# A change to a kernel

A Trainium2 kernel in Tile. Each change is traced through the code before it is run; then its result is given, and at the end why.

## The reference

~~~python
import jax, jax.numpy as jnp
from jax import lax
import numpy as np
D_MODEL = 1024
BATCH = 1
SEQ = 1024
DEPTH = 2
HEAD_DIM = 64
N_HEADS = D_MODEL // HEAD_DIM
INNER = N_HEADS * HEAD_DIM
ROT_DIM = HEAD_DIM // 4
ROPE_THETA = 500000.0
DSWA_GROUPS = ((128, 1), (512, 4), (2048, 16))
N_GROUPS = len(DSWA_GROUPS)
BLOCK = 128
N_MIXERS = 2
EPS = 1e-6
FOX_IN = 4 * INNER + N_HEADS
DSW_IN = 3 * N_GROUPS * INNER + INNER
kernel_name = "fox_dilated_swa_gated_hybrid"
def rms_norm(x, g):
    xf = x.astype(jnp.float32)
    y = xf * lax.rsqrt(jnp.mean(xf * xf, axis=-1, keepdims=True) + EPS) * g.astype(jnp.float32)
    return y.astype(x.dtype)
def rotary_tables(positions):
    inv_freq = ROPE_THETA ** (-jnp.arange(0, ROT_DIM, 2, dtype=jnp.float32) / ROT_DIM)
    ang = positions.astype(jnp.float32)[..., None] * inv_freq
    return jnp.cos(ang), jnp.sin(ang)
def apply_partial_rotary(t, cos, sin):
    half = ROT_DIM // 2
    c = cos[:, :, None, None, :].astype(t.dtype)
    s = sin[:, :, None, None, :].astype(t.dtype)
    t1, t2, rest = t[..., :half], t[..., half:ROT_DIM], t[..., ROT_DIM:]
    return jnp.concatenate([t1 * c - t2 * s, t2 * c + t1 * s, rest], axis=-1)
def fox_attention(q, k, v, c):
    B, S, H, dh = q.shape
    nq = S // BLOCK
    scale = dh ** -0.5
    qb = q.reshape(B, nq, BLOCK, H, dh).transpose(1, 0, 2, 3, 4)
    cb = c.reshape(B, nq, BLOCK, H).transpose(1, 0, 3, 2)
    c_k = c.transpose(0, 2, 1)
    key_pos = jnp.arange(S)
    def one_block(args):
        qi, ci, bi = args
        s = jnp.einsum('bqhd,bkhd->bhqk', qi, k).astype(jnp.float32) * scale
        s = s + ci[..., None] - c_k[:, :, None, :]
        q_pos = bi * BLOCK + jnp.arange(BLOCK)
        mask = key_pos[None, :] <= q_pos[:, None]
        s = jnp.where(mask, s, -jnp.inf)
        p = jax.nn.softmax(s, axis=-1).astype(v.dtype)
        return jnp.einsum('bhqk,bkhd->bqhd', p, v)
    o = lax.map(one_block, (qb, cb, jnp.arange(nq)))
    return o.transpose(1, 0, 2, 3, 4).reshape(B, S, H, dh)
def fox_mixer(h, w_in, b_f, q_g, k_g):
    B, S, _ = h.shape
    proj = h @ w_in
    q = rms_norm(proj[..., :INNER].reshape(B, S, N_HEADS, HEAD_DIM), q_g)
    k = rms_norm(proj[..., INNER:2 * INNER].reshape(B, S, N_HEADS, HEAD_DIM), k_g)
    v = proj[..., 2 * INNER:3 * INNER].reshape(B, S, N_HEADS, HEAD_DIM)
    gate = proj[..., 3 * INNER:4 * INNER]
    f_logit = proj[..., 4 * INNER:].astype(jnp.float32) + b_f.astype(jnp.float32)
    c = jnp.cumsum(jax.nn.log_sigmoid(f_logit), axis=1)
    o = fox_attention(q, k, v, c)
    return o.reshape(B, S, INNER), gate
def _band(t):
    prev = jnp.concatenate([jnp.zeros_like(t[:, :1]), t[:, :-1]], axis=1)
    return jnp.concatenate([prev, t], axis=2)
def dilated_window_attention(q, k, v, window, dilation):
    B, S, H, dh = q.shape
    r = dilation
    L = S // r
    n_back = window // r
    nb = -(-L // BLOCK)
    Lp = nb * BLOCK
    scale = dh ** -0.5
    def to_blocks(t):
        t = t.reshape(B, L, r, H, dh).transpose(0, 2, 1, 3, 4).reshape(B * r, L, H, dh)
        t = jnp.pad(t, ((0, 0), (0, Lp - L), (0, 0), (0, 0)))
        return t.reshape(B * r, nb, BLOCK, H, dh)
    qb, kb, vb = to_blocks(q), to_blocks(k), to_blocks(v)
    s = jnp.einsum('znqhd,znkhd->znhqk', qb, _band(kb)).astype(jnp.float32) * scale
    q_idx = jnp.arange(nb)[:, None] * BLOCK + jnp.arange(BLOCK)[None, :]
    k_idx = jnp.arange(nb)[:, None] * BLOCK - BLOCK + jnp.arange(2 * BLOCK)[None, :]
    dist = q_idx[:, :, None] - k_idx[:, None, :]
    mask = (dist >= 0) & (dist <= n_back) & (k_idx[:, None, :] >= 0)
    s = jnp.where(mask[None, :, None], s, -jnp.inf)
    lse = jax.nn.logsumexp(s, axis=-1)
    p = jnp.exp(s - lse[..., None]).astype(v.dtype)
    o = jnp.einsum('znhqk,znkhd->znqhd', p, _band(vb))
    o = o.reshape(B * r, Lp, H, dh)[:, :L]
    o = o.reshape(B, r, L, H, dh).transpose(0, 2, 1, 3, 4).reshape(B, S, H, dh)
    lse = lse.transpose(0, 1, 3, 2).reshape(B * r, Lp, H)[:, :L]
    lse = lse.reshape(B, r, L, H).transpose(0, 2, 1, 3).reshape(B, S, H)
    return o, lse
def dsw_mixer(h, cos, sin, w_in, q_g, k_g):
    B, S, _ = h.shape
    proj = h @ w_in
    qkv = proj[..., :3 * N_GROUPS * INNER].reshape(B, S, 3, N_GROUPS, N_HEADS, HEAD_DIM)
    gate = proj[..., 3 * N_GROUPS * INNER:]
    q = apply_partial_rotary(rms_norm(qkv[:, :, 0], q_g[:, None, :]), cos, sin)
    k = apply_partial_rotary(rms_norm(qkv[:, :, 1], k_g[:, None, :]), cos, sin)
    v = qkv[:, :, 2]
    outs, lses = [], []
    for g, (window, dilation) in enumerate(DSWA_GROUPS):
        o_g, lse_g = dilated_window_attention(q[:, :, g], k[:, :, g], v[:, :, g], window, dilation)
        outs.append(o_g)
        lses.append(lse_g)
    wts = jax.nn.softmax(jnp.stack(lses, axis=0), axis=0).astype(v.dtype)
    o = jnp.einsum('gbsh,gbshd->bshd', wts, jnp.stack(outs, axis=0))
    return o.reshape(B, S, INNER), gate
def setup_inputs(seed: int = 0) -> dict:
    key = jax.random.key(seed)
    ks = jax.random.split(key, 13)
    n_fox = (DEPTH + 1) // N_MIXERS
    n_dsw = DEPTH // N_MIXERS
    f32 = jnp.float32
    x = jax.random.normal(ks[0], (BATCH, SEQ, D_MODEL), f32)
    offset = jax.random.randint(ks[1], (BATCH, 1), 0, 4096, dtype=jnp.int32)
    positions = offset + jnp.arange(SEQ, dtype=jnp.int32)[None, :]
    norm_g = 1.0 + 0.02 * jax.random.normal(ks[2], (DEPTH, D_MODEL), f32)
    fox_w_in = jax.random.normal(ks[3], (n_fox, D_MODEL, FOX_IN), f32) * D_MODEL ** -0.5
    fox_b_f = jax.random.uniform(ks[4], (n_fox, N_HEADS), f32, minval=1.0, maxval=4.0)
    fox_q_norm = 1.0 + 0.02 * jax.random.normal(ks[5], (n_fox, HEAD_DIM), f32)
    fox_k_norm = 1.0 + 0.02 * jax.random.normal(ks[6], (n_fox, HEAD_DIM), f32)
    fox_w_out = jax.random.normal(ks[7], (n_fox, INNER, D_MODEL), f32) * (2 * INNER) ** -0.5
    dsw_w_in = jax.random.normal(ks[8], (n_dsw, D_MODEL, DSW_IN), f32) * D_MODEL ** -0.5
    dsw_q_norm = 1.0 + 0.02 * jax.random.normal(ks[9], (n_dsw, N_GROUPS, HEAD_DIM), f32)
    dsw_k_norm = 1.0 + 0.02 * jax.random.normal(ks[10], (n_dsw, N_GROUPS, HEAD_DIM), f32)
    dsw_w_out = jax.random.normal(ks[11], (n_dsw, INNER, D_MODEL), f32) * (2 * INNER) ** -0.5
    return {"x": x, "positions": positions, "norm_g": norm_g,
            "fox_w_in": fox_w_in, "fox_b_f": fox_b_f, "fox_q_norm": fox_q_norm,
            "fox_k_norm": fox_k_norm, "fox_w_out": fox_w_out,
            "dsw_w_in": dsw_w_in, "dsw_q_norm": dsw_q_norm, "dsw_k_norm": dsw_k_norm,
            "dsw_w_out": dsw_w_out}
def reference(x, positions, norm_g, fox_w_in, fox_b_f, fox_q_norm, fox_k_norm, fox_w_out,
              dsw_w_in, dsw_q_norm, dsw_k_norm, dsw_w_out):
    cos, sin = rotary_tables(positions)
    for i in range(DEPTH):
        j = i // N_MIXERS
        h = rms_norm(x, norm_g[i])
        if i % N_MIXERS == 0:
            o, gate = fox_mixer(h, fox_w_in[j], fox_b_f[j], fox_q_norm[j], fox_k_norm[j])
            w_out = fox_w_out[j]
        else:
            o, gate = dsw_mixer(h, cos, sin, dsw_w_in[j], dsw_q_norm[j], dsw_k_norm[j])
            w_out = dsw_w_out[j]
        x = x + (o * jax.nn.silu(gate)) @ w_out
    return x
_drawn_inputs = setup_inputs
def setup_inputs(seed=0):
    import zlib
    import numpy as np
    out = dict(_drawn_inputs(seed))
    spreads = {}
    factors = {'norm_g': 8.0, 'fox_q_norm': 8.0, 'fox_k_norm': 8.0, 'dsw_q_norm': 8.0, 'dsw_k_norm': 8.0}
    for name, (base, spread) in spreads.items():
        noise = np.random.default_rng([zlib.crc32(name.encode()), seed]).standard_normal(out[name].shape)
        drawn = base * np.exp(spread * noise) if base else spread * noise
        out[name] = __import__('jax').numpy.asarray(drawn.astype(out[name].dtype))
    for name, factor in factors.items():
        out[name] = (out[name] * factor).astype(out[name].dtype)
    return out
~~~

## The kernel

This version passes the check below. Parts that the changes do not touch are left out, as marked.

~~~python
import heapq
from contextlib import ExitStack
import numpy as np
import concourse.bass as bass
import concourse.tile as tile
from concourse import mybir
from concourse.masks import make_identity
from concourse._compat import with_exitstack
F32 = mybir.dt.float32
F32R = mybir.dt.float32r
F16 = mybir.dt.float16
BF16 = mybir.dt.bfloat16
I32 = mybir.dt.int32
# ... lines 14 to 18 left out
P = 128
D = 1024
S = 1024
KT = D // P
NT = S // P
NH = 16
HD = 64
NHP = NH // 2
# ... lines 27 to 30 left out
NEG = -1.0e30
BIG = 3.0e38
CB = 2
PARTS = ((0, 384), (384, 256), (640, 384))
N2 = 2 * CB
# ... lines 36 to 47 left out
class Flow:
    def __init__(self):
        self.now = self.seq = 0
        self.heap = []
    def at(self, slot, fn):
        heapq.heappush(self.heap, (slot, self.seq, fn))
        self.seq += 1
    def tick(self):
        self.now += 1
        while self.heap and self.heap[0][0] <= self.now:
# ... lines 58 to 62 left out
def trunk(ctx, tc, ins, out, cfg):
    nc = tc.nc
    if cfg["pin"]:
# ... lines 66 to 70 left out
    def pool(name, bufs, space=None):
        if space is None:
            return ctx.enter_context(tc.tile_pool(name=name, bufs=bufs))
        return ctx.enter_context(tc.tile_pool(name=name, bufs=bufs, space=space))
    const = pool("const", 1)
    w_p = pool("w", 1)
    sb = pool("sb", 2)
    sm = pool("sm", 4)
# ... lines 79 to 82 left out
    flow = Flow()
    layer = {}
    def next_layer(bufs):
        if layer:
            layer["cm"].__exit__(None, None, None)
        layer["bufs"] = bufs
        layer["cm"] = tc.tile_pool(name="layer", bufs=1)
        layer["pool"] = layer["cm"].__enter__()
    def lay(shape, dtype, name, tag):
        return layer["pool"].tile(shape, dtype, name=name, tag=tag, bufs=layer["bufs"][tag])
    next_layer(cfg["l1"])
    y_d = dram.tile([S, D], F32, name="y_d")
    x1_d = dram.tile([S, D], F32, name="x1_d")
    c_d = dram.tile([NH, S], F32, name="c_d")
    gs_d = dram.tile([S, D], F32, name="gs_d")
    xn_d = dram.tile([S, D], F32, name="xn_d")
    og_d = dram.tile([2, NHP, S, 132], F32, name="og_d")
    ident = const.tile([P, P], F32, name="ident")
    make_identity(nc, ident)
    band = const.tile([P, 2 * P], F32, name="band")
    nc.gpsimd.memset(band, 0.0)
    nc.gpsimd.affine_select(band, band, [[-1, 2 * P]], ALU.is_ge, NEG, base=P, channel_multiplier=1)
    nc.gpsimd.affine_select(band, band, [[1, 2 * P]], ALU.is_ge, NEG, base=0, channel_multiplier=-1)
    tri = band[:, P:]
    ident_b = const.tile([P, P], BF16, name="ident_b")
# ... lines 108 to 119 stand in the diff
    sg = const.tile([P, 4], F32, name="sg")
    isg = const.tile([P, 4], F32, name="isg")
    ek = const.tile([P, 4], F32, name="ek")
    iek = const.tile([P, 4], F32, name="iek")
    def pow2_floor(dst, src):
        nc.vector.tensor_single_scalar(dst.bitcast(I32), src.bitcast(I32), 0x7F800000, ALU.bitwise_and)
    def gain_tables():
        gb = lay([P, 4, 2, HD], F32, name="gb", tag="ga")
        nc.sync.dma_start(gb, gains.partition_broadcast(P))
        nc.vector.scalar_tensor_tensor(gr[:, :, 1], gb[:, :, 0], HD ** -0.5, gb[:, :, 1], ALU.mult, ALU.mult)
        nc.vector.memset(gr[:, :, 0], 1.0)
        nc.vector.tensor_reduce(ek, gb[:, :, 1, :ROT], AX.X, ALU.max, apply_absolute_value=True)
# ... lines 132 to 134 left out
        for g in range(1, 4):
            nc.vector.tensor_scalar(gr[:, g, 1, :ROT], gb[:, g, 0, :ROT], ek[:, g : g + 1], HD ** -0.5, ALU.mult, ALU.mult)
            nc.vector.tensor_scalar(gr[:, g, 0, :ROT], gb[:, g, 1, :ROT], iek[:, g : g + 1], None, ALU.mult)
# ... lines 138 to 141 left out
        for g in range(4):
            nc.vector.tensor_scalar(gr[:, g, 1], gr[:, g, 1], isg[:, g : g + 1], None, ALU.mult)
            nc.vector.tensor_scalar(gr[:, g, 0], gr[:, g, 0], sg[:, g : g + 1], None, ALU.mult)
    cs = const.tile([P, 24, ROT], F32, name="cs")
    sn = const.tile([P, 24, ROT], F32, name="sn")
    def rotary_tables():
        half = ROT // 2
        pi = sm.tile([P, 24], I32, name="rt_pi", bufs=1)
        nc.sync.dma_start(pi, pos)
        pf = sm.tile([P, 24], F32, name="rt_pf", bufs=1)
        nc.vector.tensor_copy(pf, pi)
        rt = lay([P, 5, 24, half], F32, name="rt", tag="ph")
        ang, hi, rnd, acc, tmp = (rt[:, i] for i in range(5))
        lo = ang
        for j in range(half):
            f = float(np.float32(THETA) ** np.float32(-(2.0 * j) / ROT))
            nc.vector.tensor_scalar(ang[:, :, j], pf, f, None, ALU.mult)
# ... lines 159 to 169 left out
        nc.vector.tensor_scalar(acc, lo, c2 + c3, None, ALU.mult)
# ... lines 171 to 194 left out
    class Weights:
# ... lines 196 to 235 left out
        def ahead(self):
            s0 = flow.now
# ... lines 238 to 246 left out
    def project(w, cols, last=None):
        n = w.n
        ps = under["ps"] = ps_pj.tile([P, 512], F32, name="pj", tag="pj")
# ... lines 250 to 258 left out
    def transpose_rows(row, k0, n, t, own=False):
        pt = ps_o.tile([P, 512], F32, name="pt", tag="o") if own else ps_pj.tile([P, 512], F32, name="pt", tag="pj")
        for j in range(n):
            nc.tensor.transpose(pt[:, j * P : (j + 1) * P], row[:, j * P : (j + 1) * P], ident)
        pv = pt[:, : n * P].rearrange("p (k s) -> p k s", k=n)
        dh = xh[:, k0 : k0 + n, t * P : (t + 1) * P]
        nc.scalar.copy(dh, pv)
        nc.vector.tensor_sub(xl[:, k0 : k0 + n, t * P : (t + 1) * P], pv, dh.bitcast(F32))
# ... lines 267 to 287 left out
    def load_gbc(layer):
# ... lines 289 to 293 left out
        nc.vector.tensor_scalar(gmax2[:, layer : layer + 1], gmax2[:, layer : layer + 1], 2.0 * D, None, ALU.mult)
        return gbc
    def heads_begin():
        u = sb.tile([P, 2, 4, HD], F32, name="u", tag="u", bufs=cfg["ub"])
        sq = sb.tile([P, 2, 4 * HD], F32, name="sq", tag="sq", bufs=cfg["qb"])
        return u, sq, {}
    def heads_tile(ps, gi, t, hd, vt, vs):
        u, sq = hd[:2]
        nc.vector.tensor_mul(
            u[:, t % 2].rearrange("p (a b) d -> p a b d", a=2),
            ps[:, : 4 * HD].rearrange("p (a b d) -> p a b d", a=2, b=2),
            gr[:, gi].unsqueeze(2).broadcast_to([P, 2, 2, HD]),
        )
        nc.scalar.activation(sq[:, t % 2], ps[:, : 4 * HD], AF.Square)
        if t % 2:
            with tc.high_priority(cfg["ph_"]):
                heads_sums(ps, gi, t - 1, hd)
        pv = ps[:, 256:384].rearrange("p (e d) -> p e d", e=2)
        nc.scalar.activation(vt[:, t, :, HD : 2 * HD], pv, AF.Copy, scale=vs)
        nc.vector.scalar_tensor_tensor(vt[:, t, :, :HD], pv, vs, vt[:, t, :, HD : 2 * HD], ALU.mult, ALU.subtract)
    def heads_sums(ps, gi, t, hd):
        sq, w = hd[1:]
        w["ss"], w["a"], w["y"] = (ps[:, 384 + 8 * i : 392 + 8 * i].rearrange("p (i b) -> p i b", i=2) for i in range(3))
        nc.vector.tensor_reduce(w["ss"], sq.rearrange("p i (b d) -> p i b d", d=HD), AX.X, ALU.add)
        v = w["v"] = sm.tile([P, 2, 4], F32, name="rs_v", tag="rs_v4")
        if gi > 0:
            nc.vector.tensor_scalar(v, w["ss"], 1.0 / HD, EPS, ALU.mult, ALU.add)
        else:
            nc.vector.scalar_tensor_tensor(v, w["ss"], 1.0 / HD, rx[:, 2, t : t + 2].unsqueeze(2).broadcast_to([P, 2, 4]), ALU.mult, ALU.add)
    def heads_pair(gi, t, hd):
        u, sq, w = hd
        if gi > 0:
            half = ROT // 2
            ti = (gi - 1) * NT + t
            c = cs[:, ti : ti + 2].unsqueeze(2)
            s = sn[:, ti : ti + 2].unsqueeze(2)
            ra = sm.tile([P, 2, 4, ROT], F32, name="ra", tag="ra", bufs=2)
            rb = sm.tile([P, 2, 4, ROT], F32, name="rb", tag="rb", bufs=2)
            nc.gpsimd.tensor_mul(ra, u[:, :, :, :ROT], c.broadcast_to([P, 2, 4, ROT]))
            nc.gpsimd.tensor_mul(rb[:, :, :, :half], u[:, :, :, half:ROT], s[:, :, :, :half].broadcast_to([P, 2, 4, half]))
            nc.gpsimd.tensor_mul(rb[:, :, :, half:], u[:, :, :, :half], s[:, :, :, half:].broadcast_to([P, 2, 4, half]))
            nc.gpsimd.tensor_add(u[:, :, :, :ROT], ra, rb)
        v, a, y = w["v"], w["a"], w["y"]
        r = sm.tile([P, 2, 4], F32, name="rs_y", tag="rs_y4")
        nc.scalar.activation(r, v, AF.Ln)
        nc.scalar.activation(r, r, AF.Exp, scale=-0.5)
        nc.scalar.activation(a, r, AF.Square)
        nc.vector.scalar_tensor_tensor(a, a, -0.5, v, ALU.mult, ALU.mult)
        nc.vector.scalar_tensor_tensor(y, a, 1.5, r, ALU.add, ALU.mult)
        hl = sb.tile([P, 2, 6, 2, HD], F16, name="hl", tag="hl", bufs=cfg["hb"])
        nc.vector.tensor_mul(u, u, y.unsqueeze(3).broadcast_to([P, 2, 4, HD]))
        nc.scalar.copy(hl[:, :, :4, 0], u)
        nc.gpsimd.tensor_sub(hl[:, :, :4, 1], u, hl[:, :, :4, 0])
        nc.vector.tensor_copy(hl[:, :, 4:], hl[:, :, 2:4, ::-1])
        qk_t = lay([P, 12, P], F16, name="qk_t", tag="qk_t")
        nc.sync.dma_start_transpose(qk_t, hl.rearrange("p i a b d -> p (i a b d)"))
        return qk_t.rearrange("p (i a) s -> p i a s", i=2)
    def key_runs(look):
        runs = []
        for j in look:
            if runs and j % 2 and runs[-1][0] == j - 1:
                runs[-1][1] = 2
            else:
                runs.append([j, 1])
        return runs
    def scores(s, qk, i, e, keys, more):
        c0 = 0
        for kk, j, cnt in keys:
            for h, blk in enumerate((2 + e, 4 + e)):
                nc.tensor.matmul(
                    s[:, c0 : c0 + cnt * P].rearrange("p (c s) -> p c s", c=cnt),
                    qk[:, i, blk],
                    kk[:, j : j + cnt, e],
                    start=(h == 0),
                    stop=(h == 1 and not more),
                    skip_group_check=True,
# ... lines 370 to 376 stand in the diff
        for h, (c0, n) in enumerate(PARTS):
            w2 = part(src, h + 1).ahead() if h < 2 else nxt().ahead()
            for t in range(NT):
                if h == 0 and before is not None:
                    before(t)
                pg = project(w, tile_cols(0, t))
                if w.n > n:
                    after(t, pg[:, n : w.n])
                ps = pg[:, :n]
                e = sb.tile([P, n], F32, name="ge", tag="n2k", bufs=cfg["nb"])
                nc.vector.tensor_scalar(e, ps, -1.0 if rows is None else rows[:, 1, t : t + 1], 44.0, ALU.mult, ALU.min)
# ... lines 388 to 390 left out
                if rows is None:
                    nc.vector.tensor_mul(e, e, ps)
                else:
                    nc.vector.scalar_tensor_tensor(e, e, rows[:, 0, t : t + 1], ps, ALU.mult, ALU.mult)
                nc.sync.dma_start(gs_d[t * P : (t + 1) * P, c0 : c0 + n], e)
            w = w2
        return w
    def p_transpose(ne, nk, exps, splits):
        ph = lay([P, ne, 2, nk], F16, name="ph", tag="ph")
        pt = lay([P, ne * 2 * nk // P, P], F16, name="ptt", tag="ptt")
        for p, acc in exps:
            nc.scalar.activation(p, p, AF.Exp, bias=acc, scale=-1.0)
        for e, cols, p, pool_l in splits:
            if cfg["ph"]:
                nc.scalar.copy(ph[:, e, 0, cols], p)
            else:
                nc.vector.tensor_copy(ph[:, e, 0, cols], p)
            (nc.gpsimd if pool_l else nc.vector).tensor_sub(ph[:, e, 1, cols], p, ph[:, e, 0, cols])
        nc.sync.dma_start_transpose(pt, ph.rearrange("p e a k -> p (e a k)"))
        return pt.rearrange("p (e a k) s -> p e a k s", a=2, e=ne)
    def pv(o, e, blocks, vt):
        n = len(blocks)
        for b, (hi, lo, j) in enumerate(blocks):
            nc.tensor.matmul(o[:, e, :], hi, vt[:, j, e, HD:], start=(b == 0), stop=False, skip_group_check=True)
            nc.tensor.matmul(o[:, e, :HD], hi, vt[:, j, e, :HD], start=False, stop=False, skip_group_check=True)
            nc.tensor.matmul(o[:, e, :], lo, vt[:, j, e, HD:], start=False, stop=(b == n - 1), skip_group_check=True)
    exp_tables()
    gt = const.tile([P, KT], F32, name="gt")
    nc.sync.dma_start(gt, ins["norm_gt"])
    rx = const.tile([P, 3, NT], F32, name="rx")
# ... lines 421 to 425 left out
    def split_xt(t):
        for h, xt in enumerate(xts.pop(t)):
            xv = xt.rearrange("p (k s) -> p k s", k=4)
            (nc.gpsimd if cfg["xm"] >> h & 1 else nc.vector).tensor_mul(xv, xv, gt[:, 4 * h : 4 * h + 4].unsqueeze(2).broadcast_to([P, 4, P]))
# ... lines 430 to 432 left out
    def row_factor(t):
# ... lines 434 to 436 left out
        sq = lay([P, 512], F32, name="nsq", tag="ptt")
        ss = sm.tile([P, 2], F32, name="nss", tag="nss")
        for h in range(2):
            nc.scalar.activation(sq, xr[h], AF.Square, accum_out=ss[:, h : h + 1])
        v = sm.tile([P, 3], F32, name="nv", tag="nv")
        nc.vector.tensor_add(v[:, 0:1], ss[:, 0:1], ss[:, 1:2])
        nc.vector.tensor_scalar(v[:, 0:1], v[:, 0:1], 1.0 / D, EPS, ALU.mult, ALU.add)
        nc.vector.tensor_scalar(rx[:, 2, t : t + 1], v[:, 0:1], EPS, None, ALU.mult)
        inv_sqrt(rx[:, 0, t : t + 1], v[:, 0:1], 1, v[:, 2:3])
        nc.vector.tensor_scalar(rx[:, 1, t : t + 1], rx[:, 0, t : t + 1], -1.0, None, ALU.mult)
# ... lines 447 to 456 left out
    def x_ready(t):
        if t + 2 < NT:
            load_xt(t + 2)
            split_xt(t + 2)
        if t + 1 < NT:
            row_factor(t + 1)
        if t == 1:
            load_gbc(0)
        if t == 3:
# ... lines 466 to 477 stand in the diff
        nc.vector.tensor_scalar(zt, zt, -1.0, 0.0, ALU.mult, ALU.max)
        nc.vector.tensor_add(zt, zt, a)
        flow.at(flow.now + 6, forget_sums)
    def forget_sums():
        one = sb.tile([NH, 512], F32, name="one", tag="n2k", bufs=cfg["nb"])
        nc.vector.memset(one, 1.0)
        c = lay([NH, S], F32, name="fc", tag="ph")
        for h in range(2):
            pz = ps_s.tile([P, 512], F32, name="pz", tag="s")
            for j in range(4):
                nc.tensor.transpose(pz[:NH, j * P : (j + 1) * P], zt[:, 4 * h + j], ident)
            nc.vector.tensor_tensor_scan(c[:, h * 512 : (h + 1) * 512], one, pz[:NH], c[:, 511:512] if h else 0.0, ALU.mult, ALU.add)
        nc.sync.dma_start(c_d, c)
    def urgent(fn, key, slot):
        def go():
            if cfg[key]:
                with tc.high_priority(cfg[key]):
                    fn()
            else:
# ... lines 497 to 508 stand in the diff
        both = len(pieces) == 1
        accs = {}
        ptl = {}
# ... lines 512 to 517 stand in the diff
            if t < 2:
                if e == 0:
                    st["p"] = lay([P, 2, nk], F32, name="p", tag="p")
                p = st["p"][:, e]
            else:
                p = lay([P, b - a], F32, name="p", tag="p")
            ps[e].append(p)
            s = ps_s.tile([P, 512], F32, name="s", tag="s")
            runs = [(kts[j // 2], j % 2, n) for j, n in key_runs(range(a // P, b // P))]
            scores(s, kts[t // 2], t % 2, e, runs, b < nk)
            if b == nk:
                nc.tensor.matmul(s[:, t * P - a : b - a], ident_b, tri_b, start=False, stop=True, skip_group_check=True)
            acc = st["acc"][:, c : c + 1]
            nc.vector.tensor_tensor_reduce(p, s[:, : b - a], bcs[hp, e, a // 512][:, : b - a], -1.0, accs[e], ALU.add, ALU.min, acc)
            accs[e] = acc
            pl = (cfg["pl"] & 1, cfg["pl"] >> 1 & 1)
            if c < len(pieces) - 1 or both and e == 0:
                return
            if both:
                exps = [(ps[i][0], accs[i]) for i in range(2)]
                if t < 2:
                    splits = [(slice(0, 2), slice(0, nk), st["p"], pl[1])]
                else:
                    splits = [(i, slice(0, nk), ps[i][0], pl[i]) for i in range(2)]
                pt = p_transpose(2, nk, exps, splits)
                for i in range(2):
                    ptl[i] = [(pt[:, i, 0, j], pt[:, i, 1, j], j) for j in range(t + 1)]
            else:
                exps = [(p, accs[e]) for p in ps[e]]
                splits = [(0, slice(*pieces[i]), ps[e][i], pl[i]) for i in range(2)]
                pt = p_transpose(1, nk, exps, splits)
                ptl[e] = [(pt[:, 0, 0, j], pt[:, 0, 1, j], j) for j in range(t + 1)]
        def values(e):
            if e == 0:
                st["o"] = ps_o.tile([P, 2, HD + 1], F32, name="o", tag="o")
            pv(st["o"], e, ptl[e], vt)
            if e == 1:
                finish()
        def finish():
            o = st["o"]
            rec = sm.tile([P, 2], F32, name="rec", tag="rec")
# ... lines 559 to 565 stand in the diff
                nc.sync.dma_start(y_d[t * P : (t + 1) * P, hp * P : (hp + 1) * P], y)
# ... lines 567 to 580 stand in the diff
            transpose_rows(y, KT - 1, 1, t)
            turned.add(t)
        flow.at(s, go)
    def fox_weights(hp):
        return Weights(w_fox[hp], 384, slice(256, 384), 0)
    w = gates(w_fgate, w, lambda: fox_weights(0), x_ready, forget_logits, rx)
    for hp in range(NHP):
        w2 = (fox_weights(hp + 1) if hp + 1 < NHP else part(w_fo, 0)).ahead()
# ... lines 589 to 605 stand in the diff
            heads_tile(ps, 0, t, hd, vt, vsr[:, t : t + 1])
            if t % 2:
# ... lines 608 to 614 stand in the diff
    for h, (c0, n) in enumerate(PARTS):
        w2 = (part(w_fo, h + 1) if h < 2 else part(w_gate, 0)).ahead()
        if h == 1:
            gbc2 = load_gbc(1)
            rotary_tables()
        for t in range(NT):
            rows = slice(t * P, (t + 1) * P)
            xr = sb.tile([P, n], F32, name="xr", tag="n2k", bufs=cfg["nb"])
            nc.sync.dma_start(xr, x[rows, c0 : c0 + n])
            if h == 2:
# ... lines 625 to 627 left out
            ps = project(w, tile_cols(0, t), t)
            if h < 2:
                xo = sb.tile([P, n], F32, name="xo", tag="n2k", bufs=cfg["nb"])
                nc.vector.tensor_add(xo, ps[:, :n], xr)
                nc.sync.dma_start(x1_d[rows, c0 : c0 + n], xo)
            else:
                nc.vector.tensor_add(xf[1][:, c0 - 512 :], ps[:, :n], xr)
                nc.sync.dma_start(x1_d[rows, c0:], xf[1][:, c0 - 512 :])
                xn = norm_rows(xf, gbc2)
                for i in range(2):
                    nc.sync.dma_start(xn_d[rows, i * 512 : (i + 1) * 512], xn[i])
                    flow.at(flow.now + cfg["lx"] + i, lambda xn=xn, i=i, t=t: transpose_half(xn[i], i, t))
        w = w2
    turned.clear()
    order = [(hp, 0) for hp in range(NHP)] + [(hp, g) for hp in range(NHP) for g in (2, 1)]
    def dsw_weights(ci):
        hp, g = order[ci]
        return Weights(w_dsw[g, hp], 384, slice(256, 384), 1)
# ... lines 646 to 655 stand in the diff
            look.append([t0 + i - 1, t0 + i] if b > 0 else [t0 + i])
            at.append(at[i] + 2 * len(look[i]) * P)
        n = at[2]
        st = {}
        def score():
            st["p"] = lay([P, n], F32, name="p", tag="p")
            st["dst"] = get()
            ss = [ps_s.tile([P, 512], F32, name="s2", tag="s") for e in range(2)]
            for i in range(2):
                js = range(t0 + i + 1 - len(look[i]), t0 + i + 1)
                keys = [(qks[1 + j // 2 - t0 // 2], j % 2, c) for j, c in key_runs(js)]
                for e in range(2):
                    scores(ss[i][:, 2 * e * P :], qks[1], i, e, keys, False)
            for i in range(2):
                acc = st["dst"][:, i, :, 65]
                nb = len(look[i])
                nk = nb * P
                p = st["p"][:, at[i] : at[i + 1]].rearrange("p (e k) -> p e k", e=2)
                m = mask if mask is not None else (band if nb > 1 else tri)
                for e in range(2):
                    nc.vector.tensor_tensor_reduce(p[:, e], ss[i][:, 2 * e * P : 2 * e * P + nk], m, -1.0, BIG, ALU.add, ALU.min, acc[:, e : e + 1])
                    nc.scalar.activation(p[:, e], p[:, e], AF.Exp, bias=acc[:, e : e + 1], scale=-1.0)
            ph = lay([P, 2, n], F16, name="ph", tag="ph")
            pt = st["pt"] = lay([P, 2, n // P, P], F16, name="ptt", tag="ptt")
            nc.scalar.copy(ph[:, 0], st["p"])
            nc.gpsimd.tensor_sub(ph[:, 1], st["p"], ph[:, 0])
            nc.sync.dma_start_transpose(pt.rearrange("p a k s -> p (a k) s"), ph.rearrange("p a k -> p (a k)"))
        def values():
            pt, dst = st["pt"], st["dst"]
            ob = ps_o.tile([P, 512], F32, name="ob", tag="o")
            o = ob[:, : N2 * (HD + 1)].rearrange("p (i e d) -> p i e d", i=2, e=2)
            for i in range(2):
                nb = len(look[i])
                for e in range(2):
                    k = at[i] // P + e * nb
                    pv(o[:, i], e, [(pt[:, 0, k + x], pt[:, 1, k + x], j) for x, j in enumerate(look[i])], vt)
            done(dst, ob)
        urgent(score, "ps", flow.now + LSD)
        urgent(values, "pv", flow.now + LSD + LPD)
    def weigh(cmb):
        av = cmb[0].rearrange("p g t e d -> p g (t e) d")
        nm = av[:, :, :, 65]
        mm = sm.tile([P, N2], F32, name="mm", tag="mm")
        nc.vector.tensor_reduce(mm, nm.rearrange("p g n -> p n g"), AX.X, ALU.min)
        wt = cmb[2] = sm.tile([P, 3, N2], F32, name="wt", tag="wt")
        nc.gpsimd.tensor_sub(wt, mm.unsqueeze(1).broadcast_to([P, 3, N2]), nm)
        nc.scalar.activation(wt, wt, AF.Exp)
        ag = av[:, 1:, :, : HD + 1]
        nc.gpsimd.tensor_mul(ag, ag, wt[:, 1:].unsqueeze(3).broadcast_to([P, 2, N2, HD + 1]))
        nc.gpsimd.tensor_add(ag[:, 0], ag[:, 0], ag[:, 1])
    def combine(hp, t, cmb, ob):
        gv = cmb[1].rearrange("p t (e d) -> p (t e) d", e=2)
        o = ob[:, : N2 * (HD + 1)].rearrange("p (n d) -> p n d", n=N2)
        nc.vector.tensor_mul(o, o, cmb[2][:, 0].unsqueeze(2).broadcast_to([P, N2, HD + 1]))
        nc.vector.tensor_add(o, o, cmb[0][:, 1, :, :, : HD + 1].rearrange("p t e d -> p (t e) d"))
        den = sm.tile([P, N2], F32, name="den", tag="den")
        nc.vector.reciprocal(den, o[:, :, HD])
# ... lines 713 to 719 stand in the diff
                turn_last(y2.rearrange("p (t e) d -> p t (e d)", e=2)[:, i], t0 + i, flow.now + 3 + i)
        else:
            nc.sync.dma_start(
                pair_rows(y_d[:, hp * P : (hp + 1) * P], t),
                y2.rearrange("p (t e) d -> p t (e d)", e=2),
            )
    def pair_rows(v, t):
# ... lines 727 to 733 stand in the diff
                pair_rows(og_d[gg, hp], t),
            )
        nc.sync.dma_start(cmb[1], pair_rows(gs_d[:, hp * P : (hp + 1) * P], t))
    def reload_x(t):
        xt = rows2("x2")
        for h in range(2):
            nc.sync.dma_start(xt[h], xn_d[tile_rows(1, t), h * 512 : (h + 1) * 512])
            flow.at(flow.now + 5 + h, lambda h=h: transpose_half(xt[h], h, t, True))
    for ci, (hp, g) in enumerate(order):
        w2 = (dsw_weights(ci + 1) if ci + 1 < len(order) else part(w_do, 0)).ahead()
        vt = v_tile(w.vs)
        qks = [None]
        for t in range(NT):
            if ci == NHP - 1:
                reload_x(t)
            ps = project(w, tile_cols(g, t))
            LSD, LPD = cfg["lsd"][max(0, ci - len(order) + 3)]
            if t % 2 == 0:
                hd = heads_begin()
            heads_tile(ps, g + 1, t, hd, vt, w.vs)
            if t % 2 == 0:
                continue
            t0 = t - 1
            with tc.high_priority(cfg["ph_"]):
                qks = [qks[-1], heads_pair(g + 1, t0, hd)]
            if g != 1:
                def done(og, ob, g=g, hp=hp, t0=t0):
                    nc.scalar.copy(og[:, :, :, : HD + 1], ob[:, : N2 * (HD + 1)].rearrange("p (i e d) -> p i e d", i=2, e=2))
                    rows = og_d[g // 2, hp].rearrange("(i p) d -> i p d" if g == 0 else "(p i) d -> i p d", p=P)
                    nc.sync.dma_start(rows[t0 : t0 + 2].rearrange("i p d -> p i d"), og.rearrange("p i e d -> p i (e d)"))
                    written.update(((hp, g, t0), (hp, g, t0 + 1)))
                dsw_pair(g, t0, qks, vt, done, lambda: lay([P, 2, 2, 66], F32, name="og", tag="og"), LSD, LPD)
            else:
                cmb = {}
                def get(cmb=cmb):
                    cmb[0] = lay([P, 3, CB, 2, 66], F32, name="cmb", tag="cmb")
                    return cmb[0][:, 0]
                def done(dst, ob, hp=hp, t=t, cmb=cmb):
                    if hp == NHP - 1:
                        combine(hp, t, cmb, ob)
                    else:
                        flow.at(flow.now + 1, lambda: combine(hp, t, cmb, ob))
                dsw_pair(g, t0, qks, vt, done, get, LSD, LPD)
                flow.at(flow.now + LSD + 2, lambda hp=hp, t0=t0, cmb=cmb: load_cmb(hp, t0, cmb))
                flow.at(flow.now + LSD + LPD - 5, lambda cmb=cmb: weigh(cmb))
                if hp == NHP - 1:
                    for i in range(2):
                        turn_y(t0 + i, 1, [(flow.now + a + 2 * i, flow.now + b + 2 * i) for a, b in cfg["ty2"]])
        w = w2
    for h, (c0, n) in enumerate(PARTS):
        w2 = part(w_do, h + 1).ahead() if h < 2 else None
        for t in range(NT):
            rows = tile_rows(1, t)
            xr = sb.tile([P, n], F32, name="xr", tag="n2k", bufs=cfg["nb"])
            nc.sync.dma_start(xr, x1_d[rows, c0 : c0 + n])
            ps = project(w, tile_cols(0, t), t)
            nc.vector.tensor_add(xr, ps[:, :n], xr)
            nc.sync.dma_start(out[rows, c0 : c0 + n], xr)
# ... lines 792 to 798 stand in the diff
    wi = a["fox_w_in"][0]
    wd = a["dsw_w_in"][0]
    def parts(w):
        w = w.reshape(KT, P, D).transpose(1, 0, 2)
        return [c(w[:, :, c0 : c0 + n]) for c0, n in PARTS]
    r = {}
    r["x"] = c(a["x"][0])
    ps = a["positions"][0]
    cols = [ps[tile_rows(g, t)] for g in range(3) for t in range(NT)]
    r["xt"] = c(r["x"].reshape(NT, P, KT, P).transpose(0, 3, 2, 1))
# ... lines 809 to 814 left out
    r["gains"] = c(np.stack(gl).reshape(4, 2, HD))
    r["b_f"] = c(a["fox_b_f"][0])
    r["w_fox"] = c(wi[:, : 3 * D].reshape(KT, P, 3, NHP, P)[:, :, (1, 0, 2)].transpose(3, 1, 0, 2, 4).reshape(NHP, P, KT, 384))
# ... lines 818 to 820 left out
    r["w_fgate1"] = c(np.concatenate([r["w_fgate1"], wi[:, 4 * D :].reshape(KT, P, NH).transpose(1, 0, 2)], axis=2))
    r["w_dsw"] = c(wd[:, : 9 * D].reshape(KT, P, 3, 3, NHP, P)[:, :, (1, 0, 2)].transpose(3, 4, 1, 0, 2, 5).reshape(3, NHP, P, KT, 384))
    return r
def kernel(**inputs):
# ... lines 825 to 833 left out
    with tile.TileContext(nc, schedule_with_timeline_sim=True) as tc:
        trunk(tc, ins, out, CFG)
    r = _run(nc, [feed], core_ids=[0])
    return r.results[0]["out_0"].reshape(1, S, D)
~~~

## The check

Each version is built for the chip and then run in the instruction-level simulator with its race detector on. The run must end, and the outputs must be finite and agree with the reference within bounds. A version can fail by a data race, a semaphore race, a deadlock, NaN or inf, wrong values, a read of memory that it has not written, or a refusal by the build. The simulator fills memory that was never written with NaN and refuses most reads of bytes that still belong to an earlier tile. Tile gives a tile its slot at its first write; tiles of one tag take their slots in the order in which the code first writes them, while other ready work may be reordered; a deadlock over slots is found when the kernel is built.

## Change 1, to the kernel above

~~~diff
--- before.py
+++ after.py
@@ -108,12 +108,6 @@
     nc.vector.tensor_copy(ident_b, ident)
     tri_b = const.tile([P, P], BF16, name="tri_b")
     nc.vector.tensor_copy(tri_b, tri)
-    par_i = sb.tile([P, P], I32, name="par_i", tag="n2k", bufs=cfg["nb"])
-    nc.gpsimd.iota(par_i, [[1, P]], base=P, channel_multiplier=-1)
-    nc.vector.tensor_single_scalar(par_i, par_i, 1, ALU.bitwise_and)
-    par = const.tile([P, P], F32, name="par")
-    nc.vector.tensor_scalar(par, par_i, NEG, None, ALU.mult)
-    nc.gpsimd.affine_select(par, par, [[-1, P]], ALU.is_ge, NEG, base=0, channel_multiplier=1)
     xh = const.tile([P, KT, S], F32R, name="xh")
     xl = const.tile([P, KT, S], F32R, name="xl")
     gr = const.tile([P, 4, 2, HD], F32, name="gr")
@@ -370,7 +364,7 @@
                 )
             c0 += cnt * P
     def v_tile(vs):
-        vt = sb.tile([P, NT, 2, 129], F16, name="vt", tag="vt")
+        vt = lay([P, NT, 2, 129], F16, name="vt", tag="vt")
         nc.vector.tensor_scalar(vt[:, :, :, 128], vs.unsqueeze(2).broadcast_to([P, NT, 2]), 1.0, None, ALU.mult)
         return vt
     def gates(src, w, nxt, before=None, after=None, rows=None):
@@ -466,12 +460,12 @@
             gain_tables()
     bfb = const.tile([P, NH], F32, name="bfb")
     nc.sync.dma_start(bfb, b_f.partition_broadcast(P))
-    zt = const.tile([P, NT, NH], F32, name="zt")
+    zt = lay([P, NT, NH], F32, name="zt", tag="p")
     def forget_logits(t, ps):
         nc.vector.scalar_tensor_tensor(zt[:, t], ps, rx[:, 0, t : t + 1], bfb, ALU.mult, ALU.add)
         if t < NT - 1:
             return
-        a = sm.tile([P, NT, NH], F32, name="fa", bufs=1)
+        a = lay([P, NT, NH], F32, name="fa", tag="p")
         nc.vector.scalar_tensor_tensor(a, zt, -1.0, zt, ALU.mult, ALU.max)
         nc.scalar.activation(a, a, AF.Exp, scale=-1.0)
         nc.scalar.activation(a, a, AF.Ln, bias=1.0)
@@ -497,12 +491,12 @@
                 fn()
         flow.at(slot, go)
     bcs = {}
-    def load_bc(hp, h):
-        for e in range(2):
+    def load_bc(hp, h, es=(0, 1)):
+        for e in es:
             bcs[hp, e, h] = lay([P, 512], F32, name="bc", tag="ga")
             nc.sync.dma_start(bcs[hp, e, h], c_d[2 * hp + e, h * 512 : (h + 1) * 512].partition_broadcast(P))
-    def fox_tile(hp, t, gs, kts, vt, e0):
-        LS, LP = cfg["lsf"], cfg["lpf"]
+    def fox_tile(hp, t, kts, vt, sl):
+        LP = cfg["lpf"]
         nk = (t + 1) * P
         st = {}
         pieces = [(a, min(a + 512, nk)) for a in range(0, nk, 512)]
@@ -512,6 +506,9 @@
         ps = {0: [], 1: []}
         def score(e, c):
             a, b = pieces[c]
+            if e == 0 and c == 0:
+                gs = st["gs"] = lay([P, P], F32, name="gsf", tag="gsl")
+                nc.sync.dma_start(gs, gs_d[t * P : (t + 1) * P, hp * P : (hp + 1) * P])
             if c == 0:
                 accs[e] = BIG
                 st["acc"] = sm.tile([P, 2], F32, name="acc", tag="acc", bufs=8)
@@ -559,7 +556,7 @@
             nc.vector.reciprocal(rec, o[:, :, HD])
             y = sb.tile([P, P], F32, name="y", tag="y")
             for e in range(2):
-                nc.vector.scalar_tensor_tensor(y[:, e * HD : (e + 1) * HD], o[:, e, :HD], rec[:, e : e + 1], gs[:, e * HD : (e + 1) * HD], ALU.mult, ALU.mult)
+                nc.vector.scalar_tensor_tensor(y[:, e * HD : (e + 1) * HD], o[:, e, :HD], rec[:, e : e + 1], st["gs"][:, e * HD : (e + 1) * HD], ALU.mult, ALU.mult)
             if hp == NHP - 1:
                 turn_last(y, t, flow.now + 2)
             else:
@@ -567,14 +564,14 @@
         ts, tv = cfg["fox"][both]
         for e in range(2):
             for c in range(len(pieces)):
-                urgent(lambda e=e, c=c: score(e, c), "ps", e0 + LS + ts[e * len(pieces) + c])
-            urgent(lambda e=e: values(e), "pv", e0 + LS + LP + tv[e])
+                urgent(lambda e=e, c=c: score(e, c), "ps", sl + ts[e * len(pieces) + c])
+            urgent(lambda e=e: values(e), "pv", sl + LP + tv[e])
     def turn_y(t, g, slots):
         for h, (n, (s0, s1)) in enumerate(zip((4, 3), slots)):
             def load(h=h, n=n, s1=s1):
                 yt = lay([P, 512], F32, name="yt", tag="ga")
                 nc.sync.dma_start(yt[:, : n * P], y_d[tile_rows(g, t), 512 * h : 512 * h + n * P])
-                flow.at(s1, lambda: transpose_rows(yt, 4 * h, n, t))
+                flow.at(s1, lambda: transpose_rows(yt, 4 * h, n, t, True))
             flow.at(s0, load)
     def turn_last(y, t, s):
         def go():
@@ -589,17 +586,14 @@
         s0 = flow.now
         if hp == 0:
             load_bc(0, 0)
-        flow.at(s0 + cfg["lsf"] + 5, lambda hp=hp: load_bc(hp, 1))
-        if hp + 1 < NHP:
-            flow.at(s0 + 20, lambda hp=hp: load_bc(hp + 1, 0))
+        for h, e, slot in cfg["bc"]:
+            if hp + 1 - h < NHP:
+                flow.at(s0 + slot, lambda n=hp + 1 - h, h=h, e=e: load_bc(n, h, (e,)))
         kts = []
         vt = v_tile(w.vs)
         vsr = sm.tile([P, NT], F32, name="vsr", tag="vsr")
         nc.vector.tensor_scalar(vsr, rx[:, 0], w.vs, None, ALU.mult)
         for t in range(NT):
-            if t % 2 == 0:
-                gsl = sb.tile([P, 2, P], F32, name="gsf", tag="gsl", bufs=cfg["gb"])
-                nc.sync.dma_start(gsl, gs_d[t * P : (t + 2) * P, hp * P : (hp + 1) * P].rearrange("(t p) d -> p t d", p=P))
             ps = project(w, tile_cols(0, t))
             if t % 2 == 0:
                 hd = heads_begin()
@@ -608,7 +602,8 @@
                 with tc.high_priority(cfg["ph_"]):
                     kts.append(heads_pair(0, t - 1, hd))
                 for i in range(2):
-                    fox_tile(hp, t - 1 + i, gsl[:, i], kts, vt, flow.now - 4 + 4 * i)
+                    tt = t - 1 + i
+                    fox_tile(hp, tt, kts, vt, s0 + (4 * cfg["order"][tt] + cfg["so"] if hp < NHP - 1 else 4 * tt + 20))
             if hp == NHP - 1:
                 turn_y(t, 0, [(flow.now + a, flow.now + b) for a, b in cfg["ty"]])
         w = w2
@@ -646,10 +641,20 @@
     def switch(t):
         if t == NT - 1:
             next_layer(cfg["l2"])
+            odd_keys()
+    masks = {}
+    def odd_keys():
+        par_i = lay([P, P], I32, name="par_i", tag="gsl")
+        nc.gpsimd.iota(par_i, [[1, P]], base=P, channel_multiplier=-1)
+        nc.vector.tensor_single_scalar(par_i, par_i, 1, ALU.bitwise_and)
+        par = lay([P, P], F32, name="par", tag="par")
+        nc.vector.tensor_scalar(par, par_i, NEG, None, ALU.mult)
+        nc.gpsimd.affine_select(par, par, [[-1, P]], ALU.is_ge, NEG, base=0, channel_multiplier=1)
+        masks[2] = par
     w = gates(w_gate, w, lambda: dsw_weights(0), switch)
     written = set()
     def dsw_pair(g, t0, qks, vt, done, get, LSD, LPD):
-        mask = par if g == 2 else None
+        mask = masks.get(g)
         look, at = [], [0]
         for i in range(2):
             b = ((t0 + i), i, 0)[g]
@@ -713,7 +718,7 @@
         y = o[:, :, :HD]
         nc.vector.tensor_mul(y, y, den.unsqueeze(2).broadcast_to([P, N2, HD]))
         t0 = t - CB + 1
-        y2 = sb.tile([P, N2, HD], F32, name="y2", tag="gsl", bufs=cfg["gb"])
+        y2 = lay([P, N2, HD], F32, name="y2", tag="gsl")
         nc.vector.tensor_mul(y2, y, gv)
         if hp == NHP - 1:
             for i in range(CB):
@@ -727,7 +732,7 @@
         return v.rearrange("(b p z) d -> z p b d", b=CB, p=P)[t // CB]
     def load_cmb(hp, t, cmb):
         assert all((hp, g, i) in written for g, i in [(0, i) for i in range(NT)] + [(2, t // 2), (2, t // 2 + 4)])
-        cmb[1] = sb.tile([P, CB, P], F32, name="gsd", tag="gsl", bufs=cfg["gb"])
+        cmb[1] = lay([P, CB, P], F32, name="gsd", tag="gsl")
         for gg in range(2):
             nc.sync.dma_start(
                 cmb[0][:, 1 + gg].rearrange("p t e d -> p t (e d)"),
@@ -792,7 +797,7 @@
         w = w2
     flow.drain()
     layer["cm"].__exit__(None, None, None)
-CFG = dict(pin=1, xm=2, wl=(0x50, 0x50), ps=0, pv=100, ph_=100, ph=1, wbufs=12, gb=3, pl=3, um=3, lsf=16, lpf=8, lsd=((16, 16), (14, 11), (12, 10)), ty=((2, 6), (4, 8)), ty2=((0, 4), (1, 5)), lx=6, hb=1, ub=2, qb=1, nb=3, fox=(((0, 0, 2, 2), (2, 4)), ((0, 0), (4, 4))), l1=dict(ga=7, ptt=3, ph=2, p=4, qk_t=6), l2=dict(ga=4, cmb=3, ptt=3, ph=2, p=2, qk_t=4, og=3), wload=(0, 8, 18, 20), wbound=(5, 15, 24, 26), wscale=28, wsplit=(6, 6, 16, 16, 29, 29, 30, 30))
+CFG = dict(pin=1, bc=((1, 0, 23), (1, 1, 26), (0, 0, 36), (0, 1, 44)), xm=2, wl=(0x50, 0x50), ps=0, pv=100, ph_=100, ph=1, wbufs=12, pl=3, um=3, lpf=8, lsd=((16, 16), (14, 11), (12, 10)), ty=((2, 6), (4, 8)), ty2=((0, 4), (1, 5)), lx=6, hb=1, ub=2, qb=1, nb=3, fox=(((0, 0, 2, 2), (2, 4)), ((0, 0), (4, 4))), order=(2, 3, 5, 7, 4, 6, 8, 9), so=18, l1=dict(ga=7, ptt=3, ph=2, p=4, qk_t=6, vt=3, gsl=3), l2=dict(ga=4, cmb=3, ptt=3, ph=2, p=2, qk_t=3, og=3, vt=3, gsl=3, par=1), wload=(0, 8, 18, 20), wbound=(5, 15, 24, 26), wscale=28, wsplit=(6, 6, 16, 16, 29, 29, 30, 30))
 def host_layout(inputs):
     a = {k: np.asarray(v) for k, v in inputs.items()}
     c = np.ascontiguousarray
~~~

### Trace

1. Hunks in order.
- a: `par_i`/`par` leave the prologue (tag n2k, const pool).
- b: `vt` moves from `sb` (2 bufs) to layer tag vt (3 bufs).
- c: `zt`, `fa` move to layer tag p.
- d: `load_bc` gains `es`; `fox_tile` takes `sl`.
- e: `score(0,0)` loads `gs`, tag gsl.
- f: `finish` reads `st["gs"]`.
- g: slots become `sl + ...`; `turn_y` transposes with `own=True` (PSUM tag o).
- h: bc loads follow `cfg["bc"]`; paired `gsl` load removed.
- i: `sl` from `order`/`so`.
- j: `odd_keys` in layer 2; `masks.get(g)`.
- k: `y2`, `gsd` move to layer tag gsl.
- l: CFG, including l2 `qk_t` 4 to 3.

2. Ticks. `project` is left out. The old `flow.now - 4 + 4 * i` implies 4 ticks per tile, so 32 per hp. With tile t projected over s0+4t..4t+4, pairs are registered at s0+8, 16, 24, 32. The old slot for tile tt was s0+4(tt+1)+16 = 4tt+20, which equals the new last-hp formula, confirming the count.

3. New slots for hp<7, `4*order+18`: t0=26, t1=30, t2=38, t3=46, t4=34, t5=42, t6=50, t7=54. Each lies after its registration (t4 at 34 > 24, t7 at 54 > 32). `kts[j // 2]` for j ≤ t therefore exists when `score` runs.

4. bc keys. For t≥4 the ts are (0,0,2,2): e0 scores both pieces at sl, e1 at sl+2.
- `(1,0,23)`: n=hp, h=1, e0 at 23; first use t4 at 34.
- `(1,1,26)`: first use at 36.
- `(0,0,36)`: n=hp+1, i.e. next s0+4; first use at 26.
- `(0,1,44)`: next s0+12; used at 26.
- hp=7: h=1 loads pass `7 < 8`; t4 scores at 36. hp=0 loads h=0 at s0.

Every key is set before its read. When the `c_d` store is emitted relative to s0 of hp=0 is unchanged by the diff.

5. Tag ga, 7 slots. Live spans relative to s0: h0e0 4..54, h0e1 12..56, h1e0 23..54, h1e1 26..56. At 36, h0e0 of hp+1 makes 5 live; at 44, 6. At 55 the next h1e0 is written, after both e0 tiles have their last read at 54. Peak is 6 for hp<7. In hp=7, `yt` loads come at now+2, +4 per tile, each read 4 ticks later. At s0+12..24, hp6's four bc tiles are live until 22/24, plus hp7's two h0 tiles: 6, plus up to two `yt`. Demand reaches 8 against 7. A waiting `yt` is freed by the transpose of an earlier `yt`, emitted 4 ticks after its load. At 12: h0e1(7) makes 6 bc tiles; `yt` from t1 (load 10, read 14) and t1's second (12, read 16). The second waits for the transpose at 14, which depends on its load and a tag-o slot. `turn_y` for tile t also needs hp6's `y_d` rows, and those are examined next.

6. DRAM `y_d` order. `turn_y(t, 0, ...)` at hp=7 loads columns 0..511 at now+2 and columns 512..895 (hp 4,5,6) at now+4, with now = s0+4t+4. So the second load is at s0(7)+4t+8. hp6's store of tile t occurs in `finish`, called from `values(1)` at sl+8+4, relative to s0(7) = sl+12−32:
- t0: 6, load at 8. Written.
- t1: 10, load at 12. Written.
- t2: 38+12−32 = 18, load at 16. Store emitted after the load.
- t3: 46+12−32 = 26, load at 20. Again after.
- t4: 14, load 24; t5: 22, load 28; t6: 30, load 32; t7: 34, load 36. Written.

The old schedule gave 4t+20+12−32 = 4t against load 4t+8, always earlier. Is the new schedule late for t2 and t3? `fox=(((0,0,2,2),(2,4)), ((0,0),(4,4)))` indexed by `both`: for t<4 tv=(4,4), so values(1) is at sl+8+4, as used. The condition `hp < NHP - 1` includes hp=6, so hp6 uses the permuted order.

7. Test of the offset in step 6. Is `flow.now` at `turn_y` really s0+4t+4? With the last-hp match in step 2: old sl = now−4+4i+16 with now = s0+4t+4 for odd t and tt=t−1+i gives s0+4tt+4+16 = 4tt+20. If instead now were s0+4t+c, old sl = 4tt+c+16, so the match holds for c=4. The margins of exactly 2 for t0, t1, t6, t7 fit the old pattern shifted by 6. For t2 the load precedes the store by 2 ticks, for t3 by 6. A smaller c makes it worse; closing t3 needs c of at least 10, which no 4-tick projection provides. `ty` is unchanged at `((2, 6), (4, 8))`.

8. Consequence. The load `yt[:, : n * P]` from `y_d[tile_rows(0, 2), 512:896]` is traced before the store to `y_d[256:384, 768:896]`. Dependencies follow trace order, so the pair is ordered as read then write: no race, but the load fetches columns 768..895 never written. For g=0, `tile_rows` is left out; the fox store uses rows t*P, and `turn_last(y, t)` pairs the same t, so rows 256..383 follow. `y_d` has no earlier writer in layer 1. The simulator fills such memory with NaN; the refusal stated concerns bytes of an earlier tile, and `y_d` is a fresh DRAM tile. The NaN enters `yt`, is transposed into `xh`/`xl` block 6, token columns 256..511, and is contracted by the `w_fo` projection into `x1_d` and onward to the output.

9. Remaining places.
- qk_t l1=6: hp's `kts[0]` lives to 56; next hp's pairs are written at 40, 48, 56: 4+2 = 6 until 56, the seventh waits on t7's scores, which do not need it.
- vt l1=3: lives s0..s0+66, the third is written at 64, so 3 live.
- gsl l1=3: loaded every 4 ticks, read 12 later: 3 live, the fourth waits on a `finish` at the same slot, queued earlier or independent. At the hp6/hp7 seam, hp6 t7 at 22 and hp7 t0 at 20 crowd to 4, released by `finish` at 26.
- p l1=4: `zt` and `fa` take two slots, freed by `forget_sums` before scores start.
- l2 qk_t=3: `score` at now+16 reads pairs k−1 and k; pair k+2 is written at the same tick. Pair k+2 needs the slot of k−1, freed by that score, which does not depend on k+2. Tight, with emission order within the tick left out.
- `odd_keys` writes `par` before `dsw_pair` reads `masks[2]`; `masks.get` yields None for g=0,1 as before. `iota` and `affine_select` stay on SBUF.
- `next_layer` at `switch(7)`: all fox work drained long before.
- SBUF total cannot be formed from the printed lines.

10. Weighing. The read of unwritten `y_d` columns for tiles 2 and 3 is fixed by trace order and occurs on every schedule. A build deadlock over ga, gsl, o or l2 qk_t would come earlier but is only possible. The forecast is failure by NaN from the unwritten rows, with a report as an unwritten read the next likeliest form.

Verdict before the run: it produces NaN or inf (chance of passing: 8 in 100).

### Result

The version produced NaN or inf.

~~~text
NonfiniteError: y_d_83 has 16384 nan elements, 33.33333333333333%
~~~

## Trying a fix

Steps 6 and 8 found this fault: the message's 16384 NaN elements are 128 rows by 128 columns, one third of a 128 by 384 `y_d` load. That is head pair 6's still unstored part, so its stores must come before `turn_y` loads them.

~~~diff
--- before.py
+++ after.py
@@ -604,5 +604,5 @@
                 for i in range(2):
                     tt = t - 1 + i
-                    fox_tile(hp, tt, kts, vt, s0 + (4 * cfg["order"][tt] + cfg["so"] if hp < NHP - 1 else 4 * tt + 20))
+                    fox_tile(hp, tt, kts, vt, s0 + (4 * cfg["order"][tt] + cfg["so"] if hp < NHP - 2 else 4 * tt + 20))
             if hp == NHP - 1:
                 turn_y(t, 0, [(flow.now + a, flow.now + b) for a, b in cfg["ty"]])
~~~

Head pair 6 now stores tile t at tick 4t of head pair 7, against its load at 4t+8; pair 5's last store falls at tick 2. Its scores start at 20, after the bias loads at 4 and 12. The crowded `gsl` seam, which has already built once, moves one pair earlier, where no `yt` needs tag ga. A changed slot order could still deadlock, or the NaN could have hidden another fault; both look unlikely. Chance of passing: 88 in 100.

The patched version passed the check.

The pass bears out the cause: with pair 6 on slots 4t+20, every `y_d` load follows its store. The patch cures the fault and keeps `turn_y` as it was. It gives up the permuted order for one head pair of the seven that had it. The ticks rest on the left-out `project`. The pass shows no deadlock at the seam of pairs 5 and 6. The patched version was not run on a chip.

## Why change 1 failed

The code fixes the order: instructions are traced as slots fire, and a load traced before its store has no writer to wait on. More buffers or another schedule would not bring the data into the load. Before the change, slot 4t+20 put pair 6's store at 4t on pair 7's clock, ahead of the load at 4t+8.

A chip would load whatever those DRAM bytes held into `xh`/`xl` and give wrong output (not run).

The trace in hindsight. The forecast was right. Step 6 decided it: its stores and loads for tiles 2 and 3 recount correctly.

- Step 9 is false in its gsl count at the hp6/hp7 seam, "crowd to 4, released by `finish` at 26". Four tiles are live at tick 20 and the first release is pair 6's tile 5 at 22. At tick 24 five are live in trace order against 3 slots: those loaded at 14, 18, 20, 22 and 24.
- Step 8's "onward to the output" went unreached; the message stops at `y_d`.
- Steps 2 and 7 inferred ticks from left-out `project`; step 8 rested on left-out `tile_rows`. The one-block NaN count agrees with both, though it names no tile.

The run reached simulation, so the build deadlocks doubted over ga, gsl, o and l2 qk_t did not occur; the patched version keeps ga=7, gsl=3 and l2 qk_t=3; the count for tag o is not printed.

To carry over. When a change reschedules the producers of a DRAM scratch tile in a slot-driven trace, recompute for every tile the tick of its store against the tick of each load of it, whether or not the load's offset changed, across the boundary between loop trips.
